# A change to a kernel

A Trainium2 kernel in raw Bass. Each change is traced through the code before it is run; then its result is given, and at the end why.

## The inputs

From the reference program:

~~~python
D_MODEL = 2048
BATCH = 1
SEQ = 1024
DEPTH = 1
DEC_BATCH = 8
DEC_SEQ = 16
PAST_LEN = 512
CHUNK = 64
Q_BLOCK = 128
EPS = 1e-6
D_CONV = D_MODEL // 2
CONV_WIDTH = 3
D_ATTN = D_MODEL - D_CONV
N_HEADS = 8
HEAD_DIM = D_ATTN // (2 * N_HEADS)
V_DIM = 2 * HEAD_DIM
D_PROJ = 3 * D_CONV + 3 * D_ATTN
SPLITS = (D_CONV, 2 * D_CONV, 3 * D_CONV, 3 * D_CONV + D_ATTN, 3 * D_CONV + 2 * D_ATTN)
N_GROUPS = 4
EXPERTS_PER_GROUP = 8
N_EXPERTS = N_GROUPS * EXPERTS_PER_GROUP
TOP_K = 2
D_EXPERT = 512
kernel_name = "hymba_conv_diffattn_hiermoe_stream_step"
_drawn_inputs = setup_inputs
def setup_inputs(seed: int = 0) -> dict:
    key = jax.random.key(seed)
    ks = jax.random.split(key, 24)
    nrm = lambda k, s, sc: jax.random.normal(k, s, jnp.float32) * sc
    L = DEPTH
    return {
        "x_prompt": nrm(ks[0], (BATCH, SEQ, D_MODEL), 1.0),
        "x_sample": nrm(ks[1], (DEC_BATCH, DEC_SEQ, D_MODEL), 1.0),
        "cache_k": nrm(ks[2], (L, DEC_BATCH, PAST_LEN, N_HEADS, 2, HEAD_DIM), 1.0),
        "cache_v": nrm(ks[3], (L, DEC_BATCH, PAST_LEN, N_HEADS, V_DIM), 1.0),
        "state_conv": nrm(ks[4], (L, DEC_BATCH, CONV_WIDTH - 1, D_CONV), 1.0),
        "norm_mix": 1.0 + nrm(ks[5], (L, D_MODEL), 0.02),
        "w_in": nrm(ks[6], (L, D_MODEL, D_PROJ), D_MODEL ** -0.5),
        "conv_w": nrm(ks[7], (L, CONV_WIDTH, D_CONV), CONV_WIDTH ** -0.5),
        "lambda_q1": nrm(ks[8], (L, HEAD_DIM), 0.1),
        "lambda_k1": nrm(ks[9], (L, HEAD_DIM), 0.1),
        "lambda_q2": nrm(ks[10], (L, HEAD_DIM), 0.1),
        "lambda_k2": nrm(ks[11], (L, HEAD_DIM), 0.1),
        "head_norm": 1.0 + nrm(ks[12], (L, V_DIM), 0.02),
        "w_out": nrm(ks[13], (L, D_MODEL, D_MODEL), D_MODEL ** -0.5),
        "norm_ffn": 1.0 + nrm(ks[14], (L, D_MODEL), 0.02),
        "w_router_group": nrm(ks[15], (L, D_MODEL, N_GROUPS), D_MODEL ** -0.5),
        "b_router_group": nrm(ks[16], (L, N_GROUPS), 0.01),
        "w_router_expert": nrm(ks[17], (L, D_MODEL, N_EXPERTS), D_MODEL ** -0.5),
        "b_router_expert": nrm(ks[18], (L, N_EXPERTS), 0.01),
        "w_expert_in": nrm(ks[19], (L, N_EXPERTS, D_MODEL, 2 * D_EXPERT), D_MODEL ** -0.5),
        "w_expert_out": nrm(ks[20], (L, N_EXPERTS, D_EXPERT, D_MODEL), D_EXPERT ** -0.5),
        "norm_final": 1.0 + nrm(ks[21], (D_MODEL,), 0.02),
    }
def setup_inputs(seed=0):
    import zlib
    import numpy as np
    out = dict(_drawn_inputs(seed))
    spreads = {}
    factors = {'lambda_k1': 6.625,
     'lambda_q2': 6.894,
     'head_norm': 9.5,
     'b_router_group': 15.372,
     'b_router_expert': 14.56,
     'norm_final': 7.59,
     'norm_ffn': 3.838}
    for name, (base, spread) in spreads.items():
        noise = np.random.default_rng([zlib.crc32(name.encode()), seed]).standard_normal(out[name].shape)
        drawn = base * np.exp(spread * noise) if base else spread * noise
        out[name] = __import__('jax').numpy.asarray(drawn.astype(out[name].dtype))
    for name, factor in factors.items():
        out[name] = (out[name] * factor).astype(out[name].dtype)
    return out
~~~

## The kernel

This version passes the check below. Parts that the changes do not touch are left out, as marked.

~~~python
from contextlib import ExitStack
import numpy as np
import concourse.bass as bass
from concourse import mybir
F32 = mybir.dt.float32
F32R = mybir.dt.float32r
I32 = mybir.dt.int32
U32 = mybir.dt.uint32
ALU = mybir.AluOpType
ACT = mybir.ActivationFunctionType
AX = mybir.AxisListType
ds = bass.ds
P = 128
D = 2048
PROMPT = 1024
STREAMS = 8
NEW = 16
PAST = 512
TOK = PROMPT + STREAMS * NEW
NT = TOK // P
KT = D // P
HALF = KT // 2
NB = 3
BLK = TOK // NB
DC = D // 2
CH = DC // P
HEADS = 8
DH = 64
VD = 128
# ... lines 30 to 35 left out
EXPERTS = GROUPS * PER
# ... lines 37 to 47 left out
class Ctx:
    def __init__(self, nc, io):
        self.nc, self.io, self.in_use = nc, io, []
        self.passed = nc.alloc_semaphore("passed")
    def sem(self, name):
        self.in_use.append(self.nc.alloc_semaphore(name))
        return self.in_use[-1]
# ... lines 55 to 58 left out
    def start_at_one(self, eng, *sems):
        for sem in sems:
            eng.sem_inc(sem, 1)
    def hold(self, eng):
        eng.sem_inc(self.passed, 1)
    def sems(self, name, n):
        return [self.sem(f"{name}{i}") for i in range(n)]
# ... lines 66 to 76 left out
    nc, io, sem = c.nc, c.io, c.sem
# ... lines 78 to 177 left out
def weight_chunks(c, tag, w_raw, w_hi, w_lo):
# ... lines 179 to 186 left out
    def split_chunk(pool, n):
        for half in range(2):
            part = slice(half * HALF, (half + 1) * HALF)
# ... lines 190 to 195 left out
    def products(pe, n, half, z, x_hi, x_lo):
        pe.wait_ge(split[half], n + 2)
        for b in range(NB):
            if half == 0:
                pe.wait_ge(z_kept[b], n + 1)
            cols = slice(b * BLK, (b + 1) * BLK)
# ... lines 202 to 213 left out
def phase_project(c, hT_hi, hT_lo):
    nc, io, sem = c.nc, c.io, c.sem
    NCONV = 3 * CH
    with ExitStack() as mem:
        def sb(name, shape, dt=F32):
            return mem.enter_context(nc.sbuf_tensor(name, shape, dt))
# ... lines 220 to 232 left out
        zeroed, step = sem("p_zeroed"), sem("p_conv_step")
# ... lines 234 to 240 left out
        with nc.Block() as block:
# ... lines 242 to 249 left out
            def _(pool):
                pool.memset(up[:, 0:2], 0.0).then_inc(zeroed, 1)
# ... lines 252 to 254 left out
            def _(pe):
                c.start_at_one(pe, *first_counts, e_stored, rows_stored, rows_ready)
                def turn_back(m):
                    pe.wait_ge(e_ready, m + 1 + 2 * CH)
# ... lines 259 to 273 left out
                pe.wait_ge(rows_ready, 2 * CH)
                turn_back(2 * CH - 1)
                pe.wait_ge(rows_ready, 2 * CH + 1)
# ... lines 277 to 280 left out
            def _(dve):
# ... lines 282 to 285 left out
                dve.wait_ge(zeroed, 1)
                with dve.Fori(0, CH) as t:
# ... lines 288 to 290 left out
                    dve.tensor_copy(us[:, :, 0:2], c.taps[:, ds(t, 1), 0:2 * STREAMS].rearrange(
                        "p a (s r) -> p (a s) r", s=STREAMS)).then_inc(step, 1)
                    dve.wait_ge(z_kept[2], t * 3 + 2)
                    for b in range(2):
                        dve.wait_ge(z_done[b], t * 3 + 3)
                        dve.tensor_tensor(up[:, 2 + b * BLK:2 + (b + 1) * BLK], z[:, b, 0:BLK],
                                          xs[:, b * BLK:(b + 1) * BLK], ALU.mult).then_inc(z_kept[b], 1)
                    dve.wait_ge(z_done[2], t * 3 + 3)
                    dve.tensor_tensor(up[:, 2 + 2 * BLK:2 + PROMPT], z[:, 2, 0:cut], xs[:, 2 * BLK:PROMPT],
                                      ALU.mult).then_inc(step, 1)
                    dve.tensor_tensor(us[:, :, es], z[:, 2, cut:BLK].rearrange("p (s r) -> p s r", s=STREAMS), ys,
                                      ALU.mult).then_inc(z_kept[2], 1)
                    dve.wait_ge(z_kept[2], t * 3 + 3)
                    dve.wait_ge(z_kept[1], t * 3 + 3)
                    dve.wait_ge(step, t * STEPS + 2)
                    dve.tensor_copy(tail[:, ds(t, 1), 0:2].rearrange("p a b -> p (a b)"), up[:, PROMPT:PROMPT + 2]).then_inc(step, 1)
                    dve.tensor_copy(tail[:, ds(t, 1), 2:2 + 2 * STREAMS].rearrange("p a (s r) -> p (a s) r", s=STREAMS),
                                    us[:, :, NEW:NEW + 2]).then_inc(step, 1)
                    def tap(j):
                        return c.taps[:, ds(t, 1), 2 * STREAMS + j:2 * STREAMS + j + 1].rearrange("p a b -> p (a b)")
                    dve.tensor_scalar(xs[:, 0:PROMPT], up[:, 0:PROMPT], tap(0), None, ALU.mult).then_inc(step, 1)
                    dve.tensor_scalar(ys, us[:, :, 0:NEW], tap(0), None, ALU.mult).then_inc(step, 1)
                    for j in (1, 2):
                        dve.wait_ge(step, t * STEPS + 4 + 2 * j)
                        dve.scalar_tensor_tensor(xs[:, 0:PROMPT], up[:, j:j + PROMPT], tap(j), xs[:, 0:PROMPT], ALU.mult,
                                                 ALU.add).then_inc(step, 1)
                        dve.scalar_tensor_tensor(ys, us[:, :, j:j + NEW], tap(j), ys, ALU.mult, ALU.add).then_inc(step, 1)
                    dve.wait_ge(step, t * STEPS + STEPS)
                    dve.wait_ge(e_stored, 16 * t + 1)
                    for b in range(NB):
                        dve.wait_ge(z_done[b], t * 3 + 4)
                        dve.tensor_tensor(e[:, b * BLK:(b + 1) * BLK], z[:, b, 0:BLK], xs[:, b * BLK:(b + 1) * BLK],
                                          ALU.mult).then_inc(z_kept[b], 1)
                    dve.wait_ge(z_kept[2], t * 3 + 4)
                    dve.sem_inc(e_ready, 1)
                with dve.Fori(0, CH) as t:
                    dve.wait_ge(e_stored, 16 * (t + CH) + 1)
                    for b in range(NB):
                        dve.wait_ge(z_done[b], t + NCONV + 2)
                        dve.tensor_scalar(e[:, b * BLK:(b + 1) * BLK], z[:, b, 0:BLK], SCALE, None, ALU.mult).then_inc(z_kept[b], 1)
                    dve.wait_ge(z_kept[2], t + NCONV + 2)
                    dve.sem_inc(e_ready, 1)
                def keep_rows(m):
                    dve.wait_ge(rows_stored, 16 * m + 1)
                    for b in range(NB):
                        dve.wait_ge(e_turned, NB * m + b + 1)
                        cp = dve.tensor_copy(rows[:, b * NB:(b + 1) * NB, :],
                                             tp[:, b, tr].rearrange("p (a q) -> p a q", a=NB))
                    cp.then_inc(rows_ready, 1)
# ... lines 340 to 346 left out
                keep_e(0, 16 * 2 * CH)
                with dve.Fori(1, CH + 1) as m:
                    keep_rows(m - 1)
                    keep_e(m, (m + 2 * CH) * 16)
                with dve.Fori(CH + 1, 2 * CH) as m:
                    keep_rows(m - 1)
                    keep_e(m, 16 * 3 * CH)
                keep_rows(2 * CH - 1)
                dve.wait_ge(tail_turned, 1)
                dve.tensor_copy(tail_rows[:].rearrange("p (a q) -> p a q", a=2), tp[0:2 + 2 * STREAMS, 0:2, :]).then_inc(tail_kept, 1)
            @block.scalar
            def _(act):
                with act.Fori(0, 2 * CH) as t:
                    act.wait_ge(e_ready, t + 1)
                    act.dma_start(io.chunks[ds(t, 1), :, :].rearrange("a p n -> (a p) n"), e[:]).then_inc(e_stored, 16)
                def store_rows(dram, m, done):
                    act.wait_ge(rows_ready, done + 2)
                    act.dma_start(dram.rearrange("(t p) n -> p t n", p=P)[:, :, ds(m * P, P)], rows[:]).then_inc(rows_stored, 16)
                with act.Fori(0, CH) as m:
                    act.wait_ge(e_ready, m + 2 * CH + 1)
                    act.dma_start(io.chunks[ds(m + 2 * CH, 1), :, :].rearrange("a p n -> (a p) n"), e[:]).then_inc(e_stored, 16)
                    store_rows(io.k_all, m, m)
                with act.Fori(0, CH) as m:
                    store_rows(io.v_all, m, m + CH)
                act.wait_ge(tail_kept, 1)
                act.dma_start(io.conv_all, tail_rows[:]).then_inc(tail_stored, 16)
                act.wait_ge(tail_stored, 16)
                act.wait_ge(rows_stored, 16 * 2 * CH + 1)
                act.wait_ge(e_stored, 16 * 3 * CH + 1)
def head_norm(dve, o, ssq, rstd, step, root_ready):
    dve.wait_ge(root_ready, 1)
    dve.reciprocal(rstd[:], ssq[:]).then_inc(step, 1)
    dve.wait_ge(step, 3)
    dve.tensor_tensor(o, o, rstd[:].unsqueeze(2).to_broadcast([P, HEADS, VD]), ALU.mult).then_inc(step, 1)
    dve.wait_ge(step, 4)
def norm_sums(dve, o, square, ssq, step):
    dve.tensor_tensor(square, o, o, ALU.mult).then_inc(step, 1)
    dve.wait_ge(step, 1)
    dve.tensor_reduce(ssq[:], square, AX.X, ALU.add).then_inc(step, 1)
# ... lines 386 to 599 stand in the diff
    with ExitStack() as mem:
        def sb(name, shape, dt=F32):
            return mem.enter_context(nc.sbuf_tensor(name, shape, dt))
        q = sb("a_q", [P, 2, PROMPT])
        k = sb("a_k", [P, 2, PROMPT])
        v = sb("a_v", [P, 2, QT, VD])
        pr = sb("a_pr", [P, 2, 2, PROMPT])
        at = sb("a_at", [P, 2, PROMPT])
        o = sb("a_o", [P, 2, QT, VD])
        nb, l, rl = (sb(f"a_{n}", [P, 2, 2]) for n in ("nb", "l", "rl"))
        cf = sb("a_cf", [P, 1])
        mask_q, mask_k = sb("a_mask_q", [P, P]), sb("a_mask_k", [P, P // 2])
        ssq, rstd = sb("a_ssq", [P, QT]), sb("a_rstd", [P, QT])
        a_raw = sb("a_raw", [P, TOK])
        square = a_raw[:, 0:QT * VD].rearrange("p (a b) -> p a b", a=QT)
        s_ps = mem.enter_context(nc.psum_tensor("a_s", [P, 2, PROMPT], F32))
        t_ps = mem.enter_context(nc.psum_tensor("a_t", [P, 2, 512], F32))
        o_ps = mem.enter_context(nc.psum_tensor("a_o_ps", [P, 2, 512], F32))
        head_loaded, head_used = c.sems("a_head_loaded", 2), c.sems("a_head_used", 2)
        scores_done, exp_done, bias_ready = c.sems("a_scores_done", 2), c.sems("a_exp_done", 2), c.sems("a_bias_ready", 2)
        step, mixed, mask_step = sem("a_step"), sem("a_mixed"), sem("a_mask_step")
        turned, t_kept = c.sems("a_turned", 2), c.sems("a_t_kept", 2)
        at_ready, pv_done, o_kept = sem("a_at_ready"), sem("a_pv_done"), sem("a_o_kept")
        sums_ready, root_ready, rstd_ready, scaled, normed = (sem(f"a_{n}") for n in ("sums_ready", "root_ready", "rstd_ready", "scaled", "normed"))
        squared, out_hi, out_done = sem("a_squared"), sem("a_out_hi"), sem("a_out_done")
        raw_loaded, split_hi, split_lo = sem("a_raw_loaded"), sem("a_split_hi"), sem("a_split_lo")
        so, so_square = (pr[:, slot, 1, :].rearrange("p (a b) -> p a b", a=HEADS) for slot in range(2))
        so_ssq, so_rstd = sb("a_so_ssq", [P, HEADS]), sb("a_so_rstd", [P, HEADS])
        so_loaded, so_step, so_root, so_normed, so_hi = (sem(f"a_so_{n}") for n in ("loaded", "step", "root", "normed", "hi"))
        STEPS = 2
        TURNS = {7: (0, 1), 0: (2,), 1: (3,), 2: (4,), 3: (5,), 4: (6, 7), 5: (8, 9), 6: (10, 11), "out": (12, 13),
                 "streams": (2, 3), "last out": (4, 5)}
# ... lines 632 to 637 left out
        def pair(body, eng):
            body(0, True)
            with eng.Fori(1, HEADS // 2) as it:
                body(it, False)
        with nc.Block() as block:
            @block.gpsimd
            def _(pool):
# ... lines 645 to 647 left out
                for m in range(2):
                    pool.memset(mask_q[m * DH:m * DH + 1, 0:P // 2], MASKED).then_inc(mask_step, 1)
                pool.wait_ge(mask_step, 4)
                with pool.Fori(0, HEADS // 2) as it:
                    for s in range(2):
                        h = 2 * it + s
                        pool.dma_start(a_raw[:], io.chunks[ds(h, 1), :, :].rearrange("a p n -> (a p) n")).then_inc(raw_loaded, 16)
                        pool.wait_ge(raw_loaded, 16 * (h + 1))
                        c.hold(pool)
                        hi = a_hi[:, ds(h, 1), :].rearrange("p a b -> p (a b)")
                        pool.tensor_copy(hi, a_raw[:]).then_inc(split_hi, 1)
                        pool.wait_ge(split_hi, h + 1)
                        pool.tensor_tensor(a_lo[:, ds(h, 1), :].rearrange("p a b -> p (a b)"), a_raw[:], hi, ALU.subtract).then_inc(split_lo, 1)
                        pool.wait_ge(o_kept, QT * (h + 1))
                        pool.wait_ge(split_lo, h + 2)
                        pool.tensor_tensor(square, o[:, s], o[:, s], ALU.mult).then_inc(squared, 1)
                        pool.wait_ge(rstd_ready, h + 1)
                        pool.tensor_tensor(o[:, s], o[:, s], rstd[:].unsqueeze(2).to_broadcast([P, QT, VD]), ALU.mult).then_inc(scaled, 1)
                        pool.wait_ge(scaled, h + 1)
                        pool.tensor_tensor(o[:, s], o[:, s], c.hn[:].unsqueeze(1).to_broadcast([P, QT, VD]), ALU.mult).then_inc(normed, 1)
            @block.sync
            def _(sp):
                with sp.Fori(0, HEADS // 2) as it:
                    for s in range(2):
# ... lines 672 to 674 left out
                        sp.dma_start(q[:, s, :], io.chunks[ds(h + CH, 1), :, 0:PROMPT].rearrange("a p n -> (a p) n")).then_inc(head_loaded[s], 16)
                        sp.dma_start(k[:, s, :], io.chunks[ds(h + 2 * CH, 1), :, 0:PROMPT].rearrange("a p n -> (a p) n")).then_inc(head_loaded[s], 16)
                        sp.dma_start(v[:, s, :, :], io.v_all[0:PROMPT, ds(h * VD, VD)].rearrange("(t p) e -> p t e", p=P)).then_inc(head_loaded[s], 16)
                sp.wait_ge(mixed, HEADS * QT)
                sp.dma_start(so, io.o_new.rearrange("p (a b) -> p a b", a=HEADS)).then_inc(so_loaded, 16)
            @block.tensor
            def _(pe):
                c.start_at_one(pe, *head_used, *exp_done, *t_kept, split_lo)
                def scores(s, i, g):
                    w = P * (i + 1)
                    for m in range(2):
                        part = slice(m * DH, (m + 1) * DH)
                        pe.wait_ge(exp_done[m], g + 1)
                        for b in range(0, P * (i + 1), 512):
                            e = min(b + 512, P * (i + 1))
                            mm = pe.matmul(s_ps[:, m, b:e], q[part, s, i * P:(i + 1) * P], k[part, s, b:e], start=True, stop=e < w)
                        mm = pe.matmul(s_ps[:, m, w - P // 2:w], mask_q[part, :], mask_k[part, :], start=False, stop=True)
                        mm.then_inc(scores_done[m], 1)
# ... lines 693 to 746 left out
            def _(dve):
                def bias(i, g):
                    for m in range(2):
                        dve.wait_ge(scores_done[m], g + 1)
                        dve.tensor_reduce(nb[:, i % 2, m:m + 1], s_ps[:, m, 0:P * (i + 1)], AX.X, ALU.max,
                                          negate=True).then_inc(bias_ready[m], 1)
                def mix(i, g, kept):
                    w, s = P * (i + 1), i % 2
                    if kept:
                        dve.wait_ge(o_kept, g - 1)
                    for m in range(2):
                        dve.wait_ge(exp_done[m], g + 2)
                    dve.reciprocal(rl[:, s, :], l[:, s, :]).then_inc(step, 1)
                    dve.wait_ge(step, STEPS * g + 1)
                    dve.tensor_scalar(cf[:], rl[:, s, 1:2], l[:, s, 0:1], c.neglam[:], ALU.mult, ALU.mult).then_inc(step, 1)
                    dve.wait_ge(step, STEPS * g + 2)
                    dve.scalar_tensor_tensor(pr[:, s, 0, 0:w], pr[:, s, 1, 0:w], cf[:], pr[:, s, 0, 0:w], ALU.mult, ALU.add).then_inc(mixed, 1)
# ... lines 764 to 774 left out
                def out_lo(h, turns=TURNS["out"]):
                    for n, at_turn in enumerate(turns):
                        bank, _ = bank_use(0, at_turn)
                        part = slice(n * 512, (n + 1) * 512)
# ... lines 779 to 808 left out
                for m, at_turn in enumerate(TURNS["streams"]):
                    bank, _ = bank_use(0, at_turn)
                    heads = slice(4 * m, 4 * m + 4)
# ... lines 812 to 866 left out
def phase_mix_out(c, a_hi, a_lo, o_hi, o_lo):
    nc, io, sem = c.nc, c.io, c.sem
    with ExitStack() as mem:
        def sb(name, shape, dt=F32):
            return mem.enter_context(nc.sbuf_tensor(name, shape, dt))
# ... lines 872 to 950 left out
def phase_route(c, raw, raw_loaded):
    nc, io, sem = c.nc, c.io, c.sem
    NP = TOPK * NT
    with ExitStack() as mem:
        def sb(name, shape, dt=F32):
            return mem.enter_context(nc.sbuf_tensor(name, shape, dt))
# ... lines 957 to 970 left out
        le, eq, oh1, oh2, both, carry, place = (sb(f"r_{n}", [P, NT, EXPERTS]) for n in ("le", "eq", "oh1", "oh2", "both", "carry", "place"))
# ... lines 972 to 986 left out
        consts, step, gaps_ready, exps_done = sem("r_consts"), sem("r_step"), sem("r_gaps_ready"), sem("r_exps_done")
# ... lines 988 to 1172 left out
def phase_experts(c, raw, raw_loaded):
    nc, io, sem = c.nc, c.io, c.sem
# ... lines 1175 to 1177 left out
    with ExitStack() as mem:
        def sb(name, shape, dt=F32):
            return mem.enter_context(nc.sbuf_tensor(name, shape, dt))
# ... lines 1181 to 1192 left out
        t_ps = mem.enter_context(nc.psum_tensor("e_t", [P, 2, 512], F32))
# ... lines 1194 to 1216 left out
        with nc.Block() as block:
            @block.sync
            def _(sp):
# ... lines 1220 to 1230 left out
                def body(g):
# ... lines 1232 to 1234 left out
                    nx = sp.value_load(c.group_expert[0:1, ds(g + 1, 1)], min_val=0, max_val=EXPERTS - 1)
# ... lines 1236 to 1242 left out
            def _(pool):
# ... lines 1244 to 1259 left out
                def body(g):
                    here, nx, nx2, nx3 = (pairs(pool, g + i) for i in range(4))
# ... lines 1262 to 1279 left out
            def _(pe):
# ... lines 1281 to 1295 left out
                def body(g):
                    here, nx, nx2 = (pairs(pe, g + i) for i in range(3))
# ... lines 1298 to 1360 left out
            def _(act):
# ... lines 1362 to 1377 left out
                def body(g):
                    here, nx, nx2 = (pairs(act, g + i) for i in range(3))
# ... lines 1380 to 1383 left out
                    def activate(n):
# ... lines 1385 to 1387 left out
                        for r in range(n):
                            act.wait_ge(a_turned, g + here + r + 1)
                            act.activation(aT_hi[:, r], bank(y_ps, r), ACT.Copy).then_inc(a_hi, 1)
# ... lines 1391 to 1405 left out
            def _(dve):
# ... lines 1407 to 1410 left out
                def keep_rows_lo(tile, r, quads):
                    for q in quads:
                        dve.wait_ge(x_hi, 4 * tile + q + 1)
                        dve.tensor_tensor(quad(xT_lo, r, q), bank(t_ps, q % 2), quad(xT_hi, r, q), ALU.subtract).then_inc(x_kept, 1)
# ... lines 1415 to 1427 left out
                def body(g):
                    here, nx, nx2 = (pairs(dve, g + i) for i in range(3))
                    for u in range(AHEAD, UN - 1):
                        split_lo(g, u)
                    def activate(n):
                        for r in range(n):
                            dve.wait_ge(silu_done, g + here + r + 1)
                            dve.tensor_tensor(act_rows[:, r, :], sg[:, r, :], gu_ps[:, 2 * r + 1, :], ALU.mult).then_inc(act_ready, 1)
# ... lines 1436 to 1452 left out
                    def keep(n):
                        for b in range(UOUT):
                            keep_y(dve, 1, g, here, n, b, lambda out, ps, w: dve.tensor_scalar(out, ps, w, None, ALU.mult))
                            split_lo(g + 1, b)
                    by_size(dve, here, nx, keep)
                groups(dve, count, body)
def phase_final(c):
    nc, io, sem = c.nc, c.io, c.sem
    with ExitStack() as mem:
        def sb(name, shape, dt=F32):
            return mem.enter_context(nc.sbuf_tensor(name, shape, dt))
# ... lines 1464 to 1466 left out
        loaded, stored = c.sems("f_loaded", SL), c.sems("f_stored", SL)
        g_loaded, step, summed = sem("f_g_loaded"), sem("f_step"), sem("f_summed")
        squared, root_done, rstd_done, ready = sem("f_squared"), sem("f_root_done"), sem("f_rstd_done"), sem("f_ready")
        with nc.Block() as block:
            @block.sync
            def _(sp):
                sp.dma_start(g[:], io.norm_final.to_broadcast([P, D])).then_inc(g_loaded, 16)
                with sp.Fori(0, NT // SL) as i:
                    for s in range(SL):
# ... lines 1476 to 1479 left out
                        sp.dma_start(r1[:, s, :], io.expert_rows[ds(t * P + TOK, P), :]).then_inc(loaded[s], 16)
            @block.vector
            def _(dve):
                def add(s, i, t):
                    dve.wait_ge(loaded[s], 48 * (i + 1))
                    dve.tensor_tensor(r0[:, s, :], r0[:, s, :], r1[:, s, :], ALU.add).then_inc(step, 1)
                    dve.wait_ge(step, t + 1)
                    dve.tensor_tensor(x[:, s, :], x[:, s, :], r0[:, s, :], ALU.add).then_inc(summed, 1)
                def scale(s, t):
                    dve.wait_ge(root_done, t + 1)
                    dve.reciprocal(rstd[:, s:s + 1], ssq[:, s:s + 1]).then_inc(rstd_done, 1)
                    dve.wait_ge(rstd_done, t + 1)
                    dve.scalar_tensor_tensor(x[:, s, :], x[:, s, :], rstd[:, s:s + 1], g[:], ALU.mult, ALU.mult).then_inc(ready, 1)
                dve.wait_ge(g_loaded, 16)
                add(0, 0, 0)
                with dve.Fori(0, NT // SL - 1) as i:
# ... lines 1496 to 1505 left out
            def _(act):
                c.start_at_one(act, *stored)
                with act.Fori(0, NT // SL) as i:
                    for s in range(SL):
# ... lines 1510 to 1513 left out
                        act.activation(ssq[:, s:s + 1], ssq[:, s:s + 1], ACT.Sqrt, bias=c.eps[:], scale=1.0 / D).then_inc(root_done, 1)
# ... lines 1515 to 1518 left out
class Dram:
    def __init__(self, x, cache_k, cache_v, small, norm_mix, w_in, lam, head_norm, w_out, norm_ffn, w_router, b_router,
                 w_ei, w_eo, norm_final, y_all, k_all, v_all, conv_all):
        self.x, self.cache_k, self.cache_v, self.small = x, cache_k, cache_v, small
        self.norm_mix, self.w_in, self.lam, self.head_norm, self.w_out = norm_mix, w_in, lam, head_norm, w_out
        self.norm_ffn, self.w_router, self.b_router, self.w_ei, self.w_eo = norm_ffn, w_router, b_router, w_ei, w_eo
        self.norm_final, self.y_all, self.k_all, self.v_all, self.conv_all = norm_final, y_all, k_all, v_all, conv_all
def build(nc, io):
    io.chunks = nc.dram_tensor("chunks", (3 * CH, P, TOK), F32).ap()
    io.o_new = nc.dram_tensor("o_new", (STREAMS * NEW, DC), F32).ap()
    io.x1 = nc.dram_tensor("x1", (TOK, D), F32).ap()
    io.h2 = nc.dram_tensor("h2", (TOK, D), F32).ap()
    io.slots = nc.dram_tensor("slots", (SLOT_GROUPS * GROUP, 4), I32).ap()
    io.expert_rows = nc.dram_tensor("expert_rows", (TOPK * TOK, D), F32).ap()
    with ExitStack() as stack:
        c = Ctx(nc, io)
        def sb(name, shape, dt=F32):
            return stack.enter_context(nc.sbuf_tensor(name, shape, dt))
        c.ident = sb("ident", [P, P])
        c.eps = sb("eps", [P, 1])
        c.taps = sb("taps", [P, CH, 2 * STREAMS + 3])
        c.neglam = sb("neglam", [P, 1])
        c.hn = sb("hn", [P, VD])
        c.group_expert = sb("group_expert", [1, SLOT_GROUPS], I32)
        c.group_count = sb("group_count", [1, 1], I32)
        c.group_pairs = sb("group_pairs", [1, SLOT_GROUPS], I32)
        with ExitStack() as mem:
            hT_hi = mem.enter_context(nc.sbuf_tensor("hT_hi", [P, KT, TOK], F32R))
            hT_lo = mem.enter_context(nc.sbuf_tensor("hT_lo", [P, KT, TOK], F32R))
            phase_norm(c, hT_hi, hT_lo)
            phase_project(c, hT_hi, hT_lo)
# ... lines 1550 to 1557 stand in the diff
        c.clear_semaphores()
        with ExitStack() as mem:
            raw = mem.enter_context(nc.sbuf_tensor("expert_raw", [P, RAW, D], F32))
            raw_loaded = c.sems("raw_loaded", RAW)
            phase_route(c, raw, raw_loaded)
            phase_experts(c, raw, raw_loaded)
        phase_final(c)
def kernel(x_prompt, x_sample, cache_k, cache_v, state_conv, norm_mix, w_in, conv_w, lambda_q1, lambda_k1, lambda_q2,
           lambda_k2, head_norm, w_out, norm_ffn, w_router_group, b_router_group, w_router_expert, b_router_expert,
           w_expert_in, w_expert_out, norm_final):
    import concourse.bacc as bacc
    from concourse.bass_utils import run_bass_kernel_spmd
    a = np.asarray
    arrays = dict(
        x=np.concatenate([a(x_prompt)[0], a(x_sample).reshape(STREAMS * NEW, D)]),
        cache_k=a(cache_k).reshape(STREAMS, PAST, DC),
        cache_v=a(cache_v).reshape(STREAMS, PAST, DC),
        small=np.concatenate([a(state_conv).reshape(2 * STREAMS, DC), a(conv_w).reshape(3, DC)]),
        norm_mix=a(norm_mix).reshape(1, D),
        w_in=a(w_in)[0],
        lam=np.concatenate([a(v).reshape(1, DH) for v in (lambda_q1, lambda_k1, lambda_q2, lambda_k2)], axis=1),
        head_norm=a(head_norm).reshape(1, VD),
        w_out=a(w_out)[0],
        norm_ffn=a(norm_ffn).reshape(1, D),
        w_router=np.concatenate([a(w_router_group)[0], a(w_router_expert)[0]], axis=1),
        b_router=np.concatenate([a(b_router_group), a(b_router_expert)], axis=1),
# ... lines 1584 to 1592 left out
    outs = dict(y_all=(TOK, D), k_all=(TOK, DC), v_all=(TOK, DC), conv_all=(2 + 2 * STREAMS, DC))
# ... lines 1594 to 1598 left out
    return (
        y[:PROMPT].reshape(1, PROMPT, D), y[PROMPT:].reshape(STREAMS, NEW, D),
        k[:PROMPT].reshape(1, 1, PROMPT, HEADS, 2, DH), v[:PROMPT].reshape(1, 1, PROMPT, HEADS, VD),
        conv[:2].reshape(1, 1, 2, DC),
        k[PROMPT:].reshape(1, STREAMS, NEW, HEADS, 2, DH), v[PROMPT:].reshape(1, STREAMS, NEW, HEADS, VD),
        conv[2:].reshape(1, STREAMS, 2, DC),
    )
~~~

## The check

Each version is built for the chip and then run in the instruction-level simulator with its race detector on. The run must end, and the outputs must be finite and agree with the reference within bounds. A version can fail by a data race, a semaphore race, a deadlock, NaN or inf, wrong values, a read of memory that it has not written, or a refusal by the build. The simulator fills memory that was never written with NaN and refuses most reads of bytes that still belong to an earlier tile. The race detector takes semaphore waits and drains, with what follows from them, as order. Queue order serves between TensorE's matmuls and transposes, except in the row-tile case below; on another engine it does not order a compute instruction's write after an earlier compute instruction's read, whatever the distance. It also counts as data races, when nothing orders them, two engines on one PSUM bank and 32-partition quadrant, reads included; two matmuls from different row tiles of one tiling mode into one bank and quadrant; and two Pool instructions in which different Q7 cores both read or both write the same 16 partitions, the cores being counted from each operand's start partition. A wait on an engine's compute instruction covers its earlier compute instructions. Most reads of SBUF or PSUM bytes last written under another tensor's name are refused, padding included.

## Change 1, to the kernel above

~~~diff
--- before.py
+++ after.py
@@ -386,214 +386,209 @@
 def phase_decode(c):
     nc, io, sem = c.nc, c.io, c.sem
     HG = 4
+    G = HEADS // HG
     KEYS = PAST + NEW
     PT = PAST // P
+    W = 2 * NEW
     with ExitStack() as mem:
         def sb(name, shape, dt=F32):
             return mem.enter_context(nc.sbuf_tensor(name, shape, dt))
         k = sb("d_k", [P, 2, PT, DC])
         v = sb("d_v", [P, 2, PT, DC])
-        vn = sb("d_vn", [NEW, 2, DC])
-        kT = sb("d_kT", [P, 2, HEADS, KEYS])
+        vn = sb("d_vn", [P, 2, DC])
+        kT = sb("d_kT", [P, 2, HEADS, PAST])
+        kn = sb("d_kn", [P, HEADS, P])
         qs = sb("d_q", [P, HEADS, P])
-        qx = sb("d_qx", [P, HEADS, P])
-        pr = sb("d_pr", [P, 2, KEYS])
-        mixer, mixl = sb("d_mixer", [P, HG * NEW]), sb("d_mixl", [P, 2, HG * NEW])
-        at = sb("d_at", [P, PT + 1, HG * NEW])
-        orow = sb("d_orow", [NEW, DC])
-        nb, l, rl = (sb(f"d_{n}", [P, 2]) for n in ("nb", "l", "rl"))
+        qx = sb("d_qx", [P, STREAMS, HEADS, W])
+        pr = sb("d_pr", [P, G, KEYS])
+        mixer, mixl = sb("d_mixer", [P, HG * NEW]), sb("d_mixl", [P, G, HG * NEW])
+        at = sb("d_at", [P, PT + 1, HG, W])
+        orow = sb("d_orow", [P, 2, G, VD])
+        nb, l, rl = (sb(f"d_{n}", [P, G]) for n in ("nb", "l", "rl"))
         t_ps = mem.enter_context(nc.psum_tensor("d_t", [P, 2, 512], F32))
-        s_ps = mem.enter_context(nc.psum_tensor("d_s", [P, 2, 1024], F32))
+        s_ps = mem.enter_context(nc.psum_tensor("d_s", [P, G, 1024], F32))
         at_ps = mem.enter_context(nc.psum_tensor("d_at_ps", [P, 512], F32))
-        o_ps = mem.enter_context(nc.psum_tensor("d_o_ps", [P, 512], F32))
-        k_loaded, v_loaded, kn_loaded = (c.sems(f"d_{n}_loaded", 2) for n in ("k", "v", "kn"))
-        q_loaded = sem("d_q_loaded")
+        o_ps = mem.enter_context(nc.psum_tensor("d_o_ps", [P, 4, VD], F32))
+        k_loaded, v_loaded, o_stored = (c.sems(f"d_{n}", 2) for n in ("k_loaded", "v_loaded", "o_stored"))
+        q_loaded, kn_loaded = sem("d_q_loaded"), sem("d_kn_loaded")
+        zeroed, qx_ready, mixer_step = sem("d_zeroed"), sem("d_qx_ready"), sem("d_mixer_step")
         k_turned, kT_ready = sem("d_k_turned"), c.sems("d_kT_ready", 2)
-        qx_zeroed, qx_ready, mixer_step = sem("d_qx_zeroed"), sem("d_qx_ready"), sem("d_mixer_step")
-        scores_done, step, exp_done, mixl_ready = sem("d_scores_done"), sem("d_step"), sem("d_exp_done"), sem("d_mixl_ready")
-        at_done, at_kept, o_done, o_kept, o_stored = sem("d_at_done"), sem("d_at_kept"), sem("d_o_done"), sem("d_o_kept"), sem("d_o_stored")
-        bias_ready = sem("d_bias_ready")
-        G = HEADS // HG
-        def by_stream(eng, stream):
-            with eng.Fori(0, STREAMS // 2 - 1) as i:
-                for s in range(2):
-                    stream(i, s, True)
-            stream(STREAMS // 2 - 1, 0, True)
-            stream(STREAMS // 2 - 1, 1, False)
+        scores_done, bias_ready, exp_done = sem("d_scores_done"), sem("d_bias_ready"), sem("d_exp_done")
+        rl_ready, mixl_ready = sem("d_rl_ready"), sem("d_mixl_ready")
+        at_done, at_kept, o_done, o_kept = sem("d_at_done"), sem("d_at_kept"), sem("d_o_done"), sem("d_o_kept")
+        last = STREAMS - 1
         with nc.Block() as block:
             @block.sync
             def _(sp):
+                def load_keys(b):
+                    if b >= 2:
+                        sp.wait_ge(k_turned, HEADS * (b - 1))
+                    sp.dma_start(k[:, b % 2], io.cache_k[b].rearrange("(t p) n -> p t n", p=P)).then_inc(k_loaded[b % 2], 16)
+                def load_values(b):
+                    if b >= 2:
+                        sp.wait_ge(o_done, G * (b - 1))
+                    sp.dma_start(v[:, b % 2], io.cache_v[b].rearrange("(t p) n -> p t n", p=P)).then_inc(v_loaded[b % 2], 16)
+                    if b == 0:
+                        sp.wait_ge(zeroed, 3)
+                    sp.dma_start(vn[0:NEW, b % 2, :], io.v_all[PROMPT + b * NEW:PROMPT + (b + 1) * NEW, :]).then_inc(v_loaded[b % 2], 16)
+                load_keys(0)
                 sp.dma_start(qs[:], io.chunks[CH:2 * CH, :, PROMPT:TOK].rearrange("h p n -> p h n")).then_inc(q_loaded, 16)
-                def load_keys(b, s):
-                    sp.dma_start(k[:, s], io.cache_k[ds(b, 1), :, :].rearrange("a (t p) n -> p (a t) n", p=P)).then_inc(k_loaded[s], 16)
-                def load_new_keys(b, s):
-                    sp.dma_start(kT[:, s, :, PAST:KEYS], io.chunks[2 * CH:3 * CH, :, ds(b * NEW + PROMPT, NEW)].rearrange(
-                        "h p n -> p h n")).then_inc(kn_loaded[s], 16)
-                def load_values(b, s):
-                    sp.dma_start(v[:, s], io.cache_v[ds(b, 1), :, :].rearrange("a (t p) n -> p (a t) n", p=P)).then_inc(v_loaded[s], 16)
-                    sp.dma_start(vn[:, s, :], io.v_all[ds(b * NEW + PROMPT, NEW), :]).then_inc(v_loaded[s], 16)
-                for b in range(2):
-                    load_keys(b, b)
-                    load_new_keys(b, b)
-                    load_values(b, b)
-                with sp.Fori(1, STREAMS // 2) as i:
-                    for s in range(2):
-                        b = 2 * i + s
-                        sp.wait_ge(k_turned, HEADS * (b - 1) + 1)
-                        load_keys(b, s)
-                        sp.wait_ge(scores_done, G * (b - 1) + 1)
-                        load_new_keys(b, s)
-                        sp.wait_ge(o_done, G * (b - 1) + 1)
-                        load_values(b, s)
-                sp.wait_ge(o_stored, 16 * STREAMS + 1)
+                sp.dma_start(kn[:], io.chunks[2 * CH:3 * CH, :, PROMPT:TOK].rearrange("h p n -> p h n")).then_inc(kn_loaded, 16)
+                load_keys(1)
+                load_values(0)
+                load_values(1)
+                for b in range(2, STREAMS):
+                    load_keys(b)
+                    load_values(b)
             @block.gpsimd
             def _(pool):
-                pool.memset(qx[:], 0.0).then_inc(qx_zeroed, 1)
+                pool.memset(qx[:], 0.0).then_inc(zeroed, 1)
+                pool.memset(vn[:], 0.0).then_inc(zeroed, 1)
+                pool.memset(at[:], 0.0).then_inc(zeroed, 1)
+                for b in range(STREAMS):
+                    pool.wait_ge(o_kept, G * (b + 1))
+                    for j in range(HG):
+                        pool.dma_start(io.o_new[b * NEW:(b + 1) * NEW, :].rearrange("q (g j e) -> j q g e", g=G, j=HG)[j],
+                                       orow[W * j:W * j + NEW, b % 2, :, :]).then_inc(o_stored[b % 2], 16)
+                for s in range(2):
+                    pool.wait_ge(o_stored[s], 16 * HG * (STREAMS // 2))
             @block.tensor
             def _(pe):
-                c.start_at_one(pe, k_turned, scores_done, o_done, *kT_ready, exp_done, at_kept, o_kept, at_done, o_stored)
-                def turn_keys(i, s, heads):
-                    b = 2 * i + s
+                def turn_keys(b, heads):
                     for h in heads:
                         if h == 0:
-                            pe.wait_ge(k_loaded[s], 16 * (i + 1))
-                        pe.wait_ge(kT_ready[h % 2], b * (HEADS // 2) + h // 2 + 1)
+                            pe.wait_ge(k_loaded[b % 2], 16 * (b // 2 + 1))
+                        if b * HEADS + h >= 2:
+                            pe.wait_ge(kT_ready[h % 2], b * (HEADS // 2) + h // 2)
                         for t in range(PT):
-                            mm = pe.transpose(t_ps[:, h % 2, t * P:(t + 1) * P], k[:, s, t, h * VD:(h + 1) * VD], c.ident[:])
+                            mm = pe.transpose(t_ps[:, h % 2, t * P:(t + 1) * P], k[:, b % 2, t, h * VD:(h + 1) * VD], c.ident[:])
                         mm.then_inc(k_turned, 1)
-                def scores(b, s, hg):
-                    pe.wait_ge(qx_ready, b * G + hg + 1)
-                    for lo, hi in ((0, PAST), (PAST, KEYS)):
-                        for j in range(HG):
-                            h = hg * HG + j
-                            mm = pe.matmul(s_ps[:, hg, lo:hi], qx[:, h, :], kT[:, s, h, lo:hi], start=(j == 0), stop=(j == HG - 1))
+                def scores(b, hg):
+                    if b > 0:
+                        pe.wait_ge(exp_done, (b - 1) * G + hg + 1)
+                    for j in range(HG):
+                        h = hg * HG + j
+                        pe.matmul(s_ps[W * j:W * (j + 1), hg, 0:PAST], qx[:, b, h, :], kT[:, b % 2, h, :], start=True, stop=True)
+                    for j in range(HG):
+                        h = hg * HG + j
+                        mm = pe.matmul(s_ps[W * j:W * (j + 1), hg, PAST:KEYS], qx[:, b, h, :], kn[:, h, b * NEW:(b + 1) * NEW],
+                                       start=True, stop=True)
                     mm.then_inc(scores_done, 1)
                 def mix(b, hg):
-                    pe.wait_ge(mixl_ready, b * G + hg + 1)
-                    pe.wait_ge(at_kept, b * G + hg + 1)
+                    n = b * G + hg
+                    pe.wait_ge(mixl_ready, n + 1)
+                    if n > 0:
+                        pe.wait_ge(at_kept, n)
                     for t in range(PT + 1):
                         w = min(P, KEYS - t * P)
                         mm = pe.matmul(at_ps[0:w, t * HG * NEW:(t + 1) * HG * NEW], pr[:, hg, t * P:t * P + w], mixl[:, hg, :],
                                        start=True, stop=True)
                     mm.then_inc(at_done, 1)
-                def values(b, i, s, hg):
-                    pe.wait_ge(at_kept, b * G + hg + 2)
-                    pe.wait_ge(o_kept, b * G + hg + 1)
+                def values(b, hg):
+                    n = b * G + hg
+                    pe.wait_ge(at_kept, n + 1)
+                    if n >= 2:
+                        pe.wait_ge(o_kept, n - 1)
                     if hg == 0:
-                        pe.wait_ge(v_loaded[s], 32 * (i + 1))
-                    for j in range(HG):
-                        cols = slice((hg * HG + j) * VD, (hg * HG + j + 1) * VD)
-                        for t in range(PT + 1):
-                            w = min(P, KEYS - t * P)
-                            rhs = v[:, s, t, cols] if t < PT else vn[:, s, cols]
-                            mm = pe.matmul(o_ps[0:NEW, j * VD:(j + 1) * VD], at[0:w, t, j * NEW:(j + 1) * NEW], rhs,
-                                           start=(t == 0), stop=(t == PT))
+                        pe.wait_ge(v_loaded[b % 2], 32 * (b // 2 + 1))
+                    for t in range(PT + 1):
+                        for j in range(HG):
+                            cols = slice((hg * HG + j) * VD, (hg * HG + j + 1) * VD)
+                            rhs = v[:, b % 2, t, cols] if t < PT else vn[:, b % 2, cols]
+                            mm = pe.matmul(o_ps[W * j:W * (j + 1), hg, :], at[:, t, j, :], rhs, start=(t == 0), stop=(t == PT))
                     mm.then_inc(o_done, 1)
-                def stream(i, s, more):
-                    b = 2 * i + s
-                    nx = (i + s, 1 - s)
-                    pe.wait_ge(exp_done, b * G + 1)
+                turn_keys(0, range(HEADS))
+                pe.wait_ge(qx_ready, 2)
+                pe.wait_ge(kn_loaded, 16)
+                for b in range(STREAMS):
                     for part in range(2):
-                        pe.wait_ge(kT_ready[part], (b + 1) * (HEADS // 2) + 1)
-                    pe.wait_ge(kn_loaded[s], 16 * (i + 1))
-                    scores(b, s, 0)
-                    scores(b, s, 1)
-                    if more:
-                        turn_keys(*nx, range(0, 4))
+                        pe.wait_ge(kT_ready[part], (b + 1) * (HEADS // 2))
+                    scores(b, 0)
+                    scores(b, 1)
+                    if b < last:
+                        turn_keys(b + 1, range(0, 4))
                     mix(b, 0)
-                    if more:
-                        turn_keys(*nx, range(4, 6))
-                    values(b, i, s, 0)
+                    if b < last:
+                        turn_keys(b + 1, range(4, 6))
+                    values(b, 0)
                     mix(b, 1)
-                    if more:
-                        turn_keys(*nx, range(6, 8))
-                    values(b, i, s, 1)
-                turn_keys(0, 0, range(HEADS))
-                by_stream(pe, stream)
+                    if b < last:
+                        turn_keys(b + 1, range(6, 8))
+                    values(b, 1)
             @block.vector
             def _(dve):
+                def keep_keys(b, heads):
+                    for h in heads:
+                        dve.wait_ge(k_turned, b * HEADS + h + 1)
+                        dve.tensor_copy(kT[:, b % 2, h, :], t_ps[:, 1, :]).then_inc(kT_ready[1], 1)
+                def bias(b, hg):
+                    dve.wait_ge(scores_done, b * G + hg + 1)
+                    dve.tensor_reduce(nb[:, hg:hg + 1], s_ps[:, hg, 0:KEYS], AX.X, ALU.max, negate=True).then_inc(bias_ready, 1)
+                def over_sum(b, hg):
+                    n = b * G + hg
+                    dve.wait_ge(exp_done, n + 1)
+                    dve.reciprocal(rl[:, hg:hg + 1], l[:, hg:hg + 1]).then_inc(rl_ready, 1)
+                    dve.wait_ge(rl_ready, n + 1)
+                    dve.tensor_scalar(mixl[:, hg, :], mixer[:], rl[:, hg:hg + 1], None, ALU.mult).then_inc(mixl_ready, 1)
+                def keep_mixed(b, hg):
+                    dve.wait_ge(at_done, b * G + hg + 1)
+                    w = PT * HG * NEW
+                    dve.tensor_copy(at[:, 0:PT, :, 0:NEW], at_ps[:, 0:w].rearrange("p (t j q) -> p t j q", t=PT, j=HG))
+                    dve.tensor_copy(at[0:NEW, PT, :, 0:NEW], at_ps[0:NEW, w:w + HG * NEW].rearrange(
+                        "p (j q) -> p j q", j=HG)).then_inc(at_kept, 1)
                 idv = c.ident[:].rearrange("p (h m q) -> p h m q", h=HG, m=2)
                 mv = mixer[:].rearrange("p (h q) -> p h q", h=HG)
                 dve.tensor_scalar(mv, idv[:, :, 1, :], c.neglam[:], None, ALU.mult).then_inc(mixer_step, 1)
                 dve.wait_ge(mixer_step, 1)
                 dve.tensor_tensor(mv, mv, idv[:, :, 0, :], ALU.add).then_inc(mixer_step, 1)
                 dve.wait_ge(mixer_step, 2)
-                dve.wait_ge(qx_zeroed, 1)
+                dve.wait_ge(zeroed, 3)
                 dve.wait_ge(q_loaded, 16)
-                def spread_queries(b):
-                    dve.wait_ge(scores_done, b * G + 1)
-                    for h in range(HEADS):
-                        for m in range(2):
-                            part, col = slice(m * DH, (m + 1) * DH), (2 * (h % HG) + m) * NEW
-                            cp = dve.tensor_copy(qx[part, h, col:col + NEW], qs[part, h, ds(b * NEW, NEW)])
-                        if h % HG == HG - 1:
-                            cp.then_inc(qx_ready, 1)
-                def keep_keys(b, s, heads):
-                    for h in heads:
-                        dve.wait_ge(k_turned, b * HEADS + h + 2)
-                        dve.tensor_copy(kT[:, s, h, 0:PAST], t_ps[:, 1, :]).then_inc(kT_ready[1], 1)
-                def bias(b, hg):
-                    dve.wait_ge(scores_done, b * G + hg + 2)
-                    dve.tensor_reduce(nb[:, hg:hg + 1], s_ps[:, hg, 0:KEYS], AX.X, ALU.max, negate=True).then_inc(bias_ready, 1)
-                def over_sum(b, hg):
-                    n = b * G + hg
-                    dve.wait_ge(exp_done, n + 2)
-                    dve.reciprocal(rl[:, hg:hg + 1], l[:, hg:hg + 1]).then_inc(step, 1)
-                    dve.wait_ge(step, n + 1)
-                    dve.tensor_scalar(mixl[:, hg, :], mixer[:], rl[:, hg:hg + 1], None, ALU.mult).then_inc(mixl_ready, 1)
-                def keep_mixed(b, hg):
-                    dve.wait_ge(at_done, b * G + hg + 2)
-                    w = PT * HG * NEW
-                    dve.tensor_copy(at[:, 0:PT, :].rearrange("p a b -> p (a b)"), at_ps[:, 0:w])
-                    dve.tensor_copy(at[0:NEW, PT, :], at_ps[0:NEW, w:w + HG * NEW]).then_inc(at_kept, 1)
-                def stream(i, s, more):
-                    b, nx = 2 * i + s, 1 - s
+                for m in range(2):
+                    part = slice(m * DH, (m + 1) * DH)
+                    dve.tensor_copy(qx[part, :, :, m * NEW:(m + 1) * NEW],
+                                    qs[part, :, :].rearrange("p h (b q) -> p b h q", b=STREAMS)).then_inc(qx_ready, 1)
+                keep_keys(0, range(1, HEADS, 2))
+                for b in range(STREAMS):
                     bias(b, 0)
                     bias(b, 1)
                     over_sum(b, 0)
-                    if more:
-                        keep_keys(b + 1, nx, (1, 3))
+                    if b < last:
+                        keep_keys(b + 1, (1, 3))
                     over_sum(b, 1)
                     keep_mixed(b, 0)
-                    if more:
-                        spread_queries(b + 1)
-                        keep_keys(b + 1, nx, (5,))
+                    if b < last:
+                        keep_keys(b + 1, (5,))
                     keep_mixed(b, 1)
-                    if more:
-                        keep_keys(b + 1, nx, (7,))
-                spread_queries(0)
-                keep_keys(0, 0, range(1, HEADS, 2))
-                by_stream(dve, stream)
+                    if b < last:
+                        keep_keys(b + 1, (7,))
             @block.scalar
             def _(act):
-                def keep_keys(b, s, heads):
+                def keep_keys(b, heads):
                     for h in heads:
-                        act.wait_ge(k_turned, b * HEADS + h + 2)
-                        act.activation(kT[:, s, h, 0:PAST], t_ps[:, 0, :], ACT.Copy).then_inc(kT_ready[0], 1)
+                        act.wait_ge(k_turned, b * HEADS + h + 1)
+                        act.activation(kT[:, b % 2, h, :], t_ps[:, 0, :], ACT.Copy).then_inc(kT_ready[0], 1)
                 def exps(b, hg):
                     act.wait_ge(bias_ready, b * G + hg + 1)
-                    act.wait_ge(at_done, b * G + 1)
+                    if b > 0:
+                        act.wait_ge(at_done, (b - 1) * G + hg + 1)
                     act.activation(pr[:, hg, :], s_ps[:, hg, 0:KEYS], ACT.Exp, bias=nb[:, hg:hg + 1],
                                    accum_out=l[:, hg:hg + 1]).then_inc(exp_done, 1)
                 def keep_rows(b, hg):
-                    act.wait_ge(o_done, b * G + hg + 2)
-                    if hg == 0:
-                        act.wait_ge(o_stored, 16 * b + 1)
-                    act.activation(orow[:, hg * 512:(hg + 1) * 512], o_ps[0:NEW, :], ACT.Copy).then_inc(o_kept, 1)
-                def stream(i, s, more):
-                    b, nx = 2 * i + s, 1 - s
+                    act.wait_ge(o_done, b * G + hg + 1)
+                    if hg == 0 and b >= 2:
+                        act.wait_ge(o_stored[b % 2], 16 * HG * (b // 2))
+                    act.activation(orow[:, b % 2, hg, :], o_ps[:, hg, :], ACT.Copy).then_inc(o_kept, 1)
+                keep_keys(0, range(0, HEADS, 2))
+                for b in range(STREAMS):
                     exps(b, 0)
                     exps(b, 1)
-                    if more:
-                        keep_keys(b + 1, nx, (0, 2, 4))
+                    if b < last:
+                        keep_keys(b + 1, (0, 2, 4))
                     keep_rows(b, 0)
-                    if more:
-                        keep_keys(b + 1, nx, (6,))
+                    if b < last:
+                        keep_keys(b + 1, (6,))
                     keep_rows(b, 1)
-                    act.wait_ge(o_kept, G * (b + 1) + 1)
-                    act.dma_start(io.o_new[ds(b * NEW, NEW), :], orow[:]).then_inc(o_stored, 16)
-                keep_keys(0, 0, range(0, HEADS, 2))
-                by_stream(act, stream)
 def phase_attend(c, a_hi, a_lo, o_hi, o_lo):
     nc, io, sem = c.nc, c.io, c.sem
     QT = PROMPT // P
@@ -1550,8 +1545,8 @@
         with ExitStack() as mem:
             def cat(name):
                 return mem.enter_context(nc.sbuf_tensor(name, [P, CH, TOK], F32R))
+            phase_decode(c)
             o_hi, o_lo = cat("o_hi"), cat("o_lo")
-            phase_decode(c)
             a_hi, a_lo = cat("a_hi"), cat("a_lo")
             phase_attend(c, a_hi, a_lo, o_hi, o_lo)
             phase_mix_out(c, a_hi, a_lo, o_hi, o_lo)
~~~

### Trace

1. Hunks in order.
- Decode buffers: `vn` becomes [P,2,DC]; `kT` loses the new keys to `kn`; `qx` becomes [P,8,8,32]; `at` [P,5,4,32]; `orow` [P,2,2,128]; `o_ps` [P,4,128] fp32.
- Semaphores: `start_at_one` and the `Fori` loops go; counts start at 0; `zeroed`, `rl_ready` and two `o_stored` are new.
- SP: unrolled loads of `k`, `qs`, `kn`, `v`, `vn`.
- Pool: three memsets and the `o_new` stores.
- PE: column-tiled `scores` and `values`, W = 32; `o_kept` wait becomes `n - 1`.
- DVE: `qx` filled once; `keep_mixed` writes `at[..., 0:NEW]`.
- ACT: `keep_rows` copies `o_ps[:, hg, :]` into `orow`.
- `build`: `o_hi`, `o_lo` are allocated after `phase_decode`.

2. SBUF space per partition: k 32, v 32, vn 8, kT 32, kn 4, qs 4, qx 8, pr 4.1, at 2.5, orow 2 KiB, under 1 KiB more for the rest. About 130 KiB, with the 72 KiB of `o_hi`/`o_lo` no longer live. It fits well under 208 KiB.

3. PSUM layout: `t_ps` is 4 KiB (2 banks), `s_ps` 8 KiB (4 banks), `at_ps` 2 KiB (1 bank). `o_ps` is 4 × 128 × 4 B = 2048 B, exactly one bank. The total is 8 banks. `o_ps[:, 0, :]` occupies bytes 0–511 and `o_ps[:, 1, :]` bytes 512–1023 of that same bank.

4. Key path. `load_keys(2)` waits `k_turned >= 8`, which covers all transposes of stream 0 out of slot 0. `turn_keys` for b=0, h=2 waits `kT_ready[0] >= 1`, ACT's copy of head 0 out of `t_ps[:, 0]`. For b=1, h=0 it waits 4, and for b=7, h=7 it waits `kT_ready[1] >= 31`, the copy of head 5. ACT reads bank 0 only and DVE bank 1 only. The write of `kT[:, b % 2]` for stream b+1 follows `k_turned`, a PE increment issued after `scores(b - 1)`, and that wait covers earlier PE instructions. `scores(b)` follows `kT_ready >= 4(b+1)`. These waits order the key path in both directions.

5. Zeroed buffers. Who writes `vn[16:128]`, `at[:, :, :, 16:32]`, `at[16:, PT]` and the off-diagonal blocks of `qx`? The Pool memsets, under the same names. SP waits `zeroed >= 3` before the first `vn` load, and the b=1 load is issued later on SP. DVE waits `zeroed >= 3` before writing `qx` and `at`. PE inherits this through `qx_ready >= 2`, `at_kept` and `v_loaded`. The memsets all start at partition 0, so each Q7 core keeps its own partitions. No unwritten read arises.

6. `scores`. The outputs start at partitions 0, 32, 64, 96 with K = 128, so these are column tiles of one row tile. Each has `start=True` in its own quadrant. Columns 0:512 and 512:528 lie in two separate banks per `hg`. Reuse: `scores(1, 0)` waits `exp_done >= 1`. That exp followed `bias_ready >= 1`, so DVE's reduce on the bank is covered as well. ACT reads `s_ps[:, 0]` while DVE reduces `s_ps[:, 1]`, on different banks.

7. `nb`, `l`, `rl`, `pr`, `mixl`. `bias(1, 0)` waits `scores_done >= 3`, which follows `exp_done >= 1`, the read of `nb`. `exps(1, 0)` waits `at_done >= 1`, which follows `mixl_ready >= 1` and thus the reciprocal's read of `l`. The rewrite of `rl` and `mixl` in `over_sum(1, 0)` waits `exp_done >= 3`, itself behind `at_done >= 1`. The chain holds for b=7 with `at_done >= 13 + hg`.

8. `at_ps` and `at`. `mix` n waits `at_kept >= n`, and `keep_mixed` waits `at_done >= n + 1`. Does `keep_mixed(n)` overwrite `at` under `values(n - 1)`? On PE, `values(n - 1)` precedes `mix(n)`, and the `at_done` wait covers it. The only bank users alternate strictly.

9. `o_ps` accumulation. The four j groups interleave over t, each in its own quadrant, with `start=(t == 0)`. The Trainium skill (PSUM — Partial Sum Buffer) states that groups in different quadrants of one bank are independent. The group for `hg` finishes before the other starts, so the sums are right.

10. `o_ps` between PE and ACT. Writer: `pe.matmul(o_ps[W * j:W * (j + 1), hg, :], ...)`, guarded by `if n >= 2: pe.wait_ge(o_kept, n - 1)`. Reader: `act.activation(orow[:, b % 2, hg, :], o_ps[:, hg, :], ACT.Copy).then_inc(o_kept, 1)` after `o_done >= n + 1`.
- n=0: PE writes bytes 0–511 in all four quadrants, and `o_done` becomes 1. `keep_rows(0, 0)` reads them over 128 partitions.
- n=1: there is no `o_kept` wait. PE writes bytes 512–1023 of the same bank in all four quadrants.
- n=2 waits `o_kept >= 1`, while `keep_rows(0, 1)` gives 2; n=15 waits 14, while `keep_rows(7, 0)` gives 15.
The old code, with its start at one, waited for the directly preceding copy. The new wait lags by one, as if the two halves were separate banks.

11. Does another wait order `values(0, 1)` after `keep_rows(0, 0)`? ACT's order is `exps`, `exps`, `keep_keys(1, (0, 2, 4))`, `keep_rows(0, 0)`, `keep_keys(1, (6,))`, `keep_rows(0, 1)`. PE's waits between `values(0, 0)` and `values(0, 1)` are:
- `mixl_ready >= 2`: DVE, behind `exp_done >= 2`, which precedes `keep_rows(0, 0)`.
- `at_kept >= 1`, then `>= 2`: DVE, behind `at_done` and `k_turned` only.
- h=6: `kT_ready[0] >= 4 + 3 = 7`. Stream 0 gave 4, and heads 0, 2, 4 give 5, 6, 7. The seventh is the copy just before `keep_rows(0, 0)`.
- h=7: `kT_ready[1] >= 7`, a DVE count.
None reaches the ACT read. In the other direction, ACT waited only for `o_done >= 1`. So ACT's read of `o_ps[:, 0, :]` and PE's writes of `o_ps[:, 1, :]` are unordered on one bank and the same quadrants. The same skill page says disjoint columns of one bank and quadrant still collide, and the check counts that as a data race.

12. The other parity. `values(1, 0)` follows the wait `kT_ready[0] >= 8`, which covers `keep_rows(0, 0)` only. A later wait in `scores(1, 0)`/`mix(1, 0)` reaches `exp_done >= 3` through `mixl_ready >= 3`, and `exps(1, 0)` comes after `keep_rows(0, 1)` on ACT. That parity is ordered; the fault is on every `hg == 1`.

13. Stores. Pool waits `o_kept >= 2(b+1)` and issues 4 DMAs per stream, 64 counts per slot use. ACT at b=2 waits `o_stored[0] >= 64`; stream 2's stores cannot start before that, so the count is unambiguous. The final wait is 16 × 4 × 4 = 256 per slot. `v_loaded` waits for the full 32 per use, and `load_values(2)` waits `o_done >= 2`. The row mapping is partition 32j+q to head 4g+j, matching `(g j e)`. How the end of `phase_decode` orders `o_hi`/`o_lo` reusing its bytes is not traced here.

14. Weighing. Space, operands, initialisation and semaphore counts close, and no wait cycle appears. One fault remains: ACT's `keep_rows(0, 0)` and PE's `values(0, 1)` on the single bank of `o_ps`, with no ordering on any schedule, met in the first stream. The forecast is a data race by PSUM bank conflict.

Verdict before the run: it fails with a data race (chance of passing: 4 in 100).

### Result

The version failed with a data race.

~~~text
PsumBankConflict: PSUM bank conflict (core 0): PE WRITE(d_o_ps) and the earlier Activation READ(d_o_ps) both use PSUM bank 7, partitions 0-31, and nothing orders them: the earlier instruction is Activation instruction #106 and engine PE is only synchronized with Activation instructions through #105.
Prior Instruction I-2906 : ACT Activation wait:S[d_o_done]>=1 out=[dt.float32@d_orow_set:[[512, 128], [1, 128]]] in=[dt.float32@d_o_ps_set:[[512, 128], [1, 128]], 0, 1, 0] func=ActivationFunctionType.Copy  update:S[d_o_kept]++1
Current Instruction I-1848 :  PE Matmult wait:S[d_at_kept]>=2 out=[dt.float32@d_o_ps_set+128:[[512, 32], [1, 128]]] in=[dt.float32@d_v_set+512:[[8192, 128], [1, 128]], dt.float32@d_at_set:[[640, 128], [1, 32]]] start_tensor_calc=True stop_tensor_calc=False tile_size=(128, 32) tile_position=(0, 0) 
~~~

## Trying a fix

Steps 10 and 11 found it: I-2906, behind d_o_done>=1, is keep_rows(0, 0); I-1848, behind d_at_kept>=2 and writing d_o_ps_set+128, is values(0, 1). Activation #105 is ordered, #106 is not. PE must wait for the directly preceding copy, o_kept >= n.

~~~diff
--- before.py
+++ after.py
@@ -488,6 +488,6 @@
                     n = b * G + hg
                     pe.wait_ge(at_kept, n + 1)
-                    if n >= 2:
-                        pe.wait_ge(o_kept, n - 1)
+                    if n > 0:
+                        pe.wait_ge(o_kept, n)
                     if hg == 0:
                         pe.wait_ge(v_loaded[b % 2], 32 * (b // 2 + 1))
~~~

Now n=1 waits for 1 and n=15 for 15, so every write into the one o_ps bank follows all earlier ACT reads. No cycle appears: before values(0, 1), heads 0 to 7 of stream 1 are turned, and keep_rows(0, 0) needs only heads 0, 2, 4 and o_done 1. The last stream has no key copies. No space or increment changes; what remains is a fault hidden behind this one, perhaps resting on left-out lines. Chance of passing: 90 in 100.

The patched version passed the check.

The pass shows that putting each `values` after the directly preceding copy removes the reported race; the patched version was not run on a chip. The patch cures the fault. It gives up the overlap of `values(b, 1)` with `keep_rows(b, 0)`; the even-`n` waits name an order that step 12 had already traced. Separate banks for the two `hg` slices would be another cure, but step 3's eight banks leave none free.

## Why change 1 failed

The deciding rule is in the check and in the Trainium skill (PSUM — Partial Sum Buffer): two engines on one bank and quadrant collide even at disjoint columns. Before the change, `pe.wait_ge(o_kept, b * G + hg + 1)`, with the count started at one, protected the bank.

A chip would be harmed whenever the two accesses overlap in time: that page reports `PSUM_COLLISION` and wrong read data.

The trace in hindsight. Steps 3, 10 and 11 decided it.

Three slips changed nothing. Step 4 calls the slot written for stream b+1 `kT[:, b % 2]`, as the helper spells it; with that b it is `kT[:, (b + 1) % 2]`, last read by `scores(b - 1)`. Step 11 says `at_kept` is "behind `at_done` and `k_turned` only"; it is also behind DVE's earlier waits, such as `exp_done >= 2` and `scores_done >= 2`, none of which covers `keep_rows(0, 0)`. Step 12 says "in `scores(1, 0)`/`mix(1, 0)`"; `scores(1, 0)` waits `exp_done >= 1`, and only `mix(1, 0)` waits `mixl_ready >= 3`.

Step 13 left the reuse of bytes by `o_hi`/`o_lo` untraced; the patched version keeps that allocation order and passes, which settles it for the simulator. No second fault showed.

To carry over. When a change lets TensorE run one step ahead of a PSUM reader by alternating slices of a tensor, compute each slice's bank and quadrants; for slices in one bank and quadrant, the next write must still be ordered after the directly preceding read, by a wait on it or by an order that follows from other waits.
